# A change to a kernel

A Trainium2 kernel in raw Bass. Each change is traced through the code before it is run; then its result is given, and at the end why.

## The inputs

From the reference program:

~~~python
D_MODEL = 1024
BATCH = 1
SEQ = 256
DEPTH = 2
FOX_HEADS = 4
FOX_HEAD_DIM = 64
MOBA_HEADS = 4
MOBA_HEAD_DIM = 64
MOBA_BLOCK = 256
MOBA_TOPK = 3
MOBA_Q_CHUNK = 32
MLA_HEADS = 8
MLA_NOPE_DIM = 64
MLA_ROPE_DIM = 32
MLA_V_DIM = 64
MLA_Q_RANK = 256
MLA_KV_RANK = 128
ROPE_THETA = 10000.0
T5_BUCKETS = 32
T5_MAX_DISTANCE = 128
Q_BLOCK = 128
D_FF = -(-8 * D_MODEL // (3 * 256)) * 256
RMS_EPS = 1e-6
FOX_W = FOX_HEADS * FOX_HEAD_DIM
MOBA_W = MOBA_HEADS * MOBA_HEAD_DIM
MLA_W = MLA_HEADS * MLA_V_DIM
MIX_WIDTH = FOX_W + MOBA_W + MLA_W
IN_SIZES = (FOX_W, FOX_W, FOX_W, FOX_HEADS, MOBA_W, MOBA_W, MOBA_W, MLA_Q_RANK, MLA_KV_RANK, MLA_ROPE_DIM)
IN_WIDTH = 3 * FOX_W + FOX_HEADS + 3 * MOBA_W + MLA_Q_RANK + MLA_KV_RANK + MLA_ROPE_DIM
DEPTH_2 = 4
CHUNK = 64
N_MIXERS = 3
NORM_EPS = 1e-6
N_SUBLAYER_NORMS = 6
HG_EXPAND = 128
HG_HEADS = D_MODEL // HG_EXPAND
HG_F_DIM = HG_HEADS * HG_EXPAND
HG_V_DIM = D_MODEL // HG_HEADS
HG_BLOCK = 16
HG_MID = HG_BLOCK // 2
def setup_inputs(seed=0):
    out = dict(first_inputs(seed))
    for name, value in second_inputs(seed + 1).items():
        if name != "x":
            out[name + "_2"] = value
    return out
def setup_inputs(seed=0):
    import zlib
    import numpy as np
    out = dict(_drawn_inputs(seed))
    spreads = {}
    factors = {}
    for name, (base, spread) in spreads.items():
        noise = np.random.default_rng([zlib.crc32(name.encode()), seed]).standard_normal(out[name].shape)
        drawn = base * np.exp(spread * noise) if base else spread * noise
        out[name] = __import__('jax').numpy.asarray(drawn.astype(out[name].dtype))
    for name, factor in factors.items():
        out[name] = (out[name] * factor).astype(out[name].dtype)
    return out
~~~

## The kernel

This version passes the check below. Parts that the changes do not touch are left out, as marked.

~~~python
from contextlib import ExitStack, contextmanager
import numpy as np
import concourse.bass as bass
from concourse import mybir
F32 = mybir.dt.float32
F32R = mybir.dt.float32r
U32 = mybir.dt.uint32
ALU = mybir.AluOpType
ACT = mybir.ActivationFunctionType
AXX = mybir.AxisListType.X
P = 128
S = 256
NT = S // P
D = 1024
# ... lines 15 to 47 left out
POOL_ORDER = (3, 2, 1, 0)
# ... lines 49 to 99 left out
    def step(self, name, sem=None, by=1):
        sem = sem or self.own
        key = sem.name
        self.count[key] = self.count.get(key, 0) + by
        if name:
            self.table[name] = (sem, self.count[key], tuple(i for i, _, _ in self.loops))
        return by
# ... lines 107 to 110 left out
    def at(self, name, back=0):
        if name not in self.table:
            return 1
        sem, value, where = self.table[name]
        mine = {i: reg for i, reg, _ in self.loops}
        for i in where:
            if i not in mine:
                value += (self.trips[i] - 1) * self.per.get((i, sem.name), 0)
        if back:
            value -= back * self.per.get((self.loops[-1][0], sem.name), 0)
        for i in where:
            if i in mine:
                value = mine[i] * self.per.get((i, sem.name), 0) + value
        return value
    def units(self, value, which, ring=None):
# ... lines 126 to 134 left out
        before, r, n = dict(self.count), self.r, self.n
# ... lines 136 to 145 left out
def program(nc, A, out, table, per, trips):
    ctx = ExitStack()
    with ctx:
# ... lines 149 to 157 left out
        h_both = sb("h_both", [P, KD, 2, S], F32R)
        h_hi, h_lo = (h_both[:, :, i, :] for i in range(2))
        a_hi = sb("a_hi", [P, 3, S], F32R)
        a_lo = sb("a_lo", [P, 3, S], F32R)
# ... lines 162 to 169 left out
        at = [0]
# ... lines 171 to 183 left out
        B = [ctx.enter_context(nc.psum_tensor(f"B{i}", [P, 512], F32)) for i in range(4)]
        Yt = ctx.enter_context(nc.psum_tensor("Y", [P, NT, D], F32))
        B += [Yt[:, i // 2, (i % 2) * 512:(i % 2) * 512 + 512] for i in range(4)]
        B = [b[:, :] for b in B]
# ... lines 188 to 196 left out
        unit_multiplied = sem("unit_multiplied")
# ... lines 198 to 208 left out
        def shape3(v, k):
            return v.rearrange("p (k n) -> p k n", k=k)
# ... lines 211 to 234 left out
        at[0] = 0
# ... lines 236 to 252 left out
        at[0] = 0
# ... lines 254 to 259 left out
        dpT = m([3, P])
        dstat = m([4, 32])
        o_hi = [a_hi[:, 0:2, :]] + [h_hi[:, 2 * u:2 * u + 2, :] for u in range(1, 4)]
        o_lo = [a_lo[:, 0:2, :]] + [h_lo[:, 2 * u:2 * u + 2, :] for u in range(1, 4)]
        lamrow = m([4, HD])
        lam2 = m([16])
        diff_row = m([S])
        do = xn
        at[0] = 0
        band = m([4, S + P])
        pu = m([4, NT, CH])
        rows_c, ident_c = tmp[:, 0:P], tmp[:, P:P + 8]
        bucket = tmp[:, 3 * P:3 * P + T5_W]
        rows_v, rows_w = (xn[:, 1, i * P:i * P + P] for i in range(2))
        EARLY_DIRECT, EARLY_SUMMED = 3, (4, 5, 6, 7)
        def half_columns(v, g):
            return v.rearrange("p (a b) -> p a b", a=2)[:, :, g * (v.shape[1] // 4):(g + 1) * (v.shape[1] // 4)]
        def cols(w, c0, n):
            return w[:, c0:c0 + n].rearrange("(k p) n -> p k n", p=P)
        def wrows(w, r0, k):
            return w[r0:r0 + k * P, :].rearrange("(k p) n -> p k n", p=P)
        hgrn_units = [(g * D + c * CH) for c in range(4) for g in ((1, 0, 2, 3) if c else (2, 3, 1, 0))]
# ... lines 282 to 303 left out
        def wide(p, tag):
            return folded(p) and tag in ("second", "loop")
# ... lines 306 to 314 left out
        def job_number(p, place, i):
            before = sum(len(j) for j in FFN_JOBS[0].values()) if p == "F1" else 0
# ... lines 317 to 327 left out
        def _(sp):
            st = steps(sp, output_stored)
            def load(src, k=KD):
# ... lines 331 to 334 left out
                sp.dma_start(shape3(raw[slot][:, 0:k * n], k) if k > 1 else raw[slot][:, 0:n], src)\
# ... lines 336 to 338 left out
            def ada_unit(l, third, k):
                load(A["w_ada"][l][k * P:k * P + P, third * ADA_W:third * ADA_W + ADA_W], 1)
# ... lines 341 to 345 left out
            def ffn(p, wgu, wdn):
                def jobs(place):
                    for n, (what, i) in enumerate(jobs_of(p).get(place, ()), job_number(p, place, 0) or 0):
# ... lines 349 to 353 left out
                        if what == "gate":
                            c = 2 * ADA_W + D
                            src = A["w_ada"][int(p[1])][2 * i * P:2 * i * P + 2 * P, c:c + D].rearrange("(k p) n -> p k n", p=P)
                            sp.dma_start(shape3(job_raw[slot], 2), src).then_inc(job_loaded[slot], 16)
# ... lines 358 to 424 left out
            for i in range(4):
# ... lines 426 to 434 left out
                else:
                    for c in POOL_ORDER:
                        load(cols(A["pool_w_in_2"][0], c * CH, CH))
                    load(A["pool_w_group_2"][0].rearrange("g (k p) n -> p (g k) n", p=P))
                    out_rows(A["pool_w_out_2"][0], POOL_ORDER)
# ... lines 440 to 445 left out
        def _(pe):
            st = steps(pe, tensor_step, {unit_multiplied.name: RING})
            pe.sem_inc(unit_multiplied, RING)
            def mm3(o, lh, ll, rh, rl, first, last):
                pe.matmul(o, lh, rh, start=first, stop=False)
                pe.matmul(o, lh, rl, start=False, stop=False)
                return pe.matmul(o, ll, rh, start=False, stop=last)
# ... lines 453 to 461 left out
            def stationary(o, name, ready=None, kt=KD, halfway=None):
                hi, lo = unit()
                for c in range(2):
                    if halfway and c:
                        halfway()
                    for k in range(kt):
# ... lines 468 to 470 left out
                        mm = mm3(o[:, c * S:c * S + S], hi[:, s], lo[:, s], h_hi[:, k, :], h_lo[:, k, :],
                                 k == 0, k == kt - 1)
                mm.then_inc(unit_multiplied, st.step(name, unit_multiplied))
            def stationary_wide(banks, name, halfway=None):
                hi, lo = unit()
                for c in range(2):
                    if halfway and c:
                        halfway()
                    for k in range(KD):
                        s = slice(k * CH + c * P, k * CH + c * P + P)
                        pe.matmul(B[banks[c]], hi[:, s], h_both[:, k, :, :].rearrange("p a b -> p (a b)"), start=k == 0, stop=False)
                        mm = pe.matmul(B[banks[c]][:, 0:S], lo[:, s], h_hi[:, k, :], start=False, stop=k == KD - 1)
                mm.then_inc(unit_multiplied, st.step(name, unit_multiplied))
            def moving(os, name, n, lh, ll, kt, stride, halfway=None):
                hi, lo = unit()
                for t in range(NT):
                    if halfway and t:
                        halfway()
                    for c, (o, w) in enumerate(os[t]):
                        for k in range(kt):
                            s = slice(k * stride + c * 512, k * stride + c * 512 + w)
                            mm = mm3(o, lh[:, k, t * P:t * P + P], ll[:, k, t * P:t * P + P], hi[:, s], lo[:, s],
                                     k == 0, k == kt - 1)
                mm.then_inc(unit_multiplied, st.step(name, unit_multiplied))
            def into_y(name, lh, ll, first, last):
                hi, lo = unit()
                for t in range(NT):
                    mm = into_y_tile(t, hi, lo, lh, ll, first, last)
                mm.then_inc(unit_multiplied, st.step(name, unit_multiplied))
            def into_y_tile(t, hi, lo, lh, ll, first, last, follower=None, halfway=None):
                for k in range(2):
                    if halfway and k:
                        halfway()
                    for c in range(2):
# ... lines 505 to 507 left out
                        mm = mm3(B[4 + 2 * t + c], lh[:, k, t * P:t * P + P], ll[:, k, t * P:t * P + P],
                                 hi[:, s], lo[:, s], first and k == 0, last and k == 1)
# ... lines 510 to 514 left out
            def into_y_pair(p, names, parts, first, last, before, between=0):
                units = []
                for t in range(NT):
                    for i, (lh, ll) in enumerate(parts):
# ... lines 519 to 523 left out
                        mm = into_y_tile(t, *units[i], lh, ll, first and i == 0, last and i == 1, follower)
# ... lines 525 to 595 left out
            def by_tokens(o, n):
                def work(w, t, ready, part=None, ks=range(KD)):
                    hi, lo = w
                    out = o[:, t * n:t * n + n]
                    for k in ks:
# ... lines 601 to 603 left out
                        if part == "rounded":
                            pe.matmul(out, h_hi[:, k, rows_of], hi[:, s], start=k == 0, stop=False)
                            mm = pe.matmul(out, h_lo[:, k, rows_of], hi[:, s], start=False, stop=False)
                        elif part == "rest":
                            mm = pe.matmul(out, h_hi[:, k, rows_of], lo[:, s], start=False, stop=k == KD - 1)
                        else:
                            mm = mm3(out, h_hi[:, k, rows_of], h_lo[:, k, rows_of], hi[:, s], lo[:, s], k == 0, k == KD - 1)
                    return mm
                return work
            def stationary_half(o, w, c, name=None):
                hi, lo = w
                for k in range(KD):
                    s = slice(k * CH + c * P, k * CH + c * P + P)
                    mm = mm3(o[:, c * S:c * S + S], hi[:, s], lo[:, s], h_hi[:, k, :], h_lo[:, k, :], k == 0, k == KD - 1)
                if name:
                    mm.then_inc(unit_multiplied, st.step(name, unit_multiplied))
            def moving_half(o, w, t, name=None):
                hi, lo = w
                for k in range(KD):
                    s = slice(k * CH, k * CH + CH)
                    mm = mm3(o[:, t * CH:t * CH + CH], h_hi[:, k, t * P:t * P + P], h_lo[:, k, t * P:t * P + P],
# ... lines 625 to 627 left out
            def ffn(p, after=lambda c: None):
# ... lines 629 to 643 left out
                def down(tag, prev, back, first):
                    pe.wait_ge(vector_step, st.at(f"{p}.{prev}.act", back))
                    into_y(f"{p}.{tag}.down", a_hi, a_lo, first, False)
# ... lines 647 to 649 left out
                (first_pair_folded if folded(p) else first_pair)\
                    (p, ((by_tokens(B[0], CH), f"{p}.first.gate"), (by_tokens(B[1], CH), f"{p}.first.up")))
                if folded(p):
                    def halfway():
                        pe.wait_ge(scalar_step, st.at(f"{p}.first.silu"))
                        spread_inverse(p, B[2])
                    stationary_wide(GATE_BANKS, f"{p}.second.gate", halfway)
                else:
                    pe.wait_ge(scalar_step, st.at(f"{p}.first.silu"))
                    stationary(B[0], f"{p}.second.gate")
                pe.wait_ge(vector_step, st.at(f"{p}.first.mul"))
# ... lines 661 to 664 left out
                mm.then_inc(tensor_step, st.step(f"{p}.first.turned"))
                if folded(p):
                    pe.wait_ge(scalar_step, st.at(f"{p}.inverse.ev"))
                    stationary_wide(UP_BANKS, f"{p}.second.up")
                else:
                    stationary(B[1], f"{p}.second.up")
                down("second", "first", 0, True)
# ... lines 672 to 684 left out
                into_y_pair(p, (f"{p}.last.down", f"{p}.end.down"), ((a_hi, a_lo), (h_hi, h_lo)), False, True,
                            last_inputs)
            def mixer1(l):
                p = f"M{l}"
                first = st.r
                def take(e):
                    st.r = first + MIX_LOADS[l].index(e)
                    return unit()
                def at(e):
                    st.r = first + MIX_LOADS[l].index(e)
                first_pair(p, ((by_tokens(B[0], CH), f"{p}.c_q"), (by_tokens(B[1], CH), f"{p}.c_kv")), l == 0)
                at("v_f")
                moving([[(B[2 + t][:, 0:CH + 4], CH + 4)] for t in range(NT)], f"{p}.v_f", CH + 4, h_hi, h_lo, KD, CH + 4)
# ... lines 698 to 710 left out
                moving([[(B[1], 512), (B[2][:, 0:256], 256)], [(B[3], 512), (B[2][:, 256:512], 256)]],
                       f"{p}.uq", 768, a_hi, a_lo, 2, 768)
# ... lines 713 to 719 left out
                moving([[(B[0], 512)], [(B[4], 512)]], f"{p}.ukv0", 512, a_hi[:, 2:3, :], a_lo[:, 2:3, :], 1, 512)
                pe.wait_ge(scalar_step, st.at(f"{p}.uq.ev"))
                at("ukv1")
                moving([[(B[5], 512)], [(B[1], 512)]], f"{p}.ukv1", 512, a_hi[:, 2:3, :], a_lo[:, 2:3, :], 1, 512)
# ... lines 724 to 756 left out
                def values(j):
                    kind, h = HEADS[j]
                    pe.wait_ge(scalar_step, st.at(f"{p}.pT{j}"))
                    if j % 4 == 0 and j:
                        pe.wait_ge(vector_step, st.at(f"{p}.ob{j // 4 - 1}"))
                    if j == 12:
                        pe.wait_ge(scalar_step, st.at(f"{p}.v_m.ev"))
                    v, c = (vc, h) if kind == "mla" else (vfm, h + 4 * (kind == "moba"))
                    for t in range(NT):
                        for k in range(t + 1):
                            mm = pe.matmul(B[3][:, t * CH + (j % 4) * HD:t * CH + (j % 4) * HD + HD],
                                           pT[:, j % 2, (t + k) * P:(t + k) * P + P], v[:, k, c * HD:c * HD + HD],
                                           start=k == 0, stop=k == t)
                    mm.then_inc(tensor_step, st.step(f"{p}.o{j}"))
# ... lines 771 to 790 left out
                def out_unit(w, u, t):
                    return into_y_tile(t, *w, h_hi[:, 2 * u:2 * u + 2, :], h_lo[:, 2 * u:2 * u + 2, :], u == 0, False)
# ... lines 793 to 835 left out
                for s in range(19):
# ... lines 837 to 841 left out
                    if s >= 3:
                        values(s - 3)
# ... lines 844 to 856 left out
                into_y_pair(p, (f"{p}.out3", f"{p}.out1"), [(h_hi[:, 2 * u:2 * u + 2, :], h_lo[:, 2 * u:2 * u + 2, :]) for u in (3, 1)],
# ... lines 858 to 867 left out
            def hgrn(p):
# ... lines 869 to 872 left out
                def moving_unit(u, e, c, halfway=None):
                    if c:
                        pe.wait_ge(st.sem_of(f"{p}.{e}{c - 1}.ev"), st.at(f"{p}.{e}{c - 1}.ev"))
                    moving([[(B[u][:, t * CH:t * CH + CH], CH)] for t in range(NT)], f"{p}.{e}{c}", CH, h_hi, h_lo, KD, CH, halfway)
# ... lines 877 to 941 left out
                def out_pair(u):
# ... lines 943 to 947 left out
                    into_y_pair(p, (f"{p}.out{u}", f"{p}.out{u + 1}"),
                                [(h_hi[:, 2 * v:2 * v + 2, :], h_lo[:, 2 * v:2 * v + 2, :]) for v in (u, u + 1)],
# ... lines 950 to 966 left out
            def diff(p):
# ... lines 968 to 999 left out
                def values(j):
                    h, t = divmod(j, 2)
                    pe.wait_ge(scalar_step, st.at(f"{p}.pT{j}"))
                    if j % 4 == 0:
                        pe.wait_ge(scalar_step, st.at(f"{p}.v{j // 4}.ev"))
                        if j:
                            pe.wait_ge(scalar_step, st.at(f"{p}.osq{j // 4 - 1}"))
                    o = B[3][:, t * CH + h % 2 * P:t * CH + h % 2 * P + P]
                    for k in range(t + 1):
                        mm = pe.matmul(o, dpT[:, t + k, :], dv[:, k, h * P:h * P + P], start=k == 0, stop=k == t)
                    mm.then_inc(tensor_step, st.step(f"{p}.o{j}"))
# ... lines 1011 to 1045 left out
                for s in range(19):
# ... lines 1047 to 1056 left out
                    if s >= 3:
                        values(s - 3)
# ... lines 1059 to 1066 left out
            def pooling(p):
                first, second, third, fourth = POOL_ORDER
                def banded(g):
                    pe.wait_ge(scalar_step, st.at(f"{p}.p{g}.ev"))
                    for c in range(2):
                        u = lambda t: pu[:, g, t, c * P:c * P + P]
                        pe.matmul(B[g][:, c * S:c * S + S], u(0), band[:, g, 0:S], start=True, stop=False)
                        mm = pe.matmul(B[g][:, c * S + P:c * S + S], u(1), band[:, g, S:S + P], start=False, stop=True)
                    mm.then_inc(tensor_step, st.step(f"{p}.pooled{g}"))
                first_pair_folded(p, ((by_tokens(B[first], CH), f"{p}.p{first}"), (by_tokens(B[second], CH), f"{p}.p{second}")))
# ... lines 1077 to 1089 stand in the diff
                        for k in range(2):
                            s = slice((2 * g + k) * CH + c * P, (2 * g + k) * CH + c * P + P)
                            mm = mm3(B[g][:, c * S:c * S + S], hi[:, s], lo[:, s], h_hi[:, 2 * g + k, :],
                                     h_lo[:, 2 * g + k, :], k == 0, k == 1)
                    if g != POOL_ORDER[-1]:
                        mm.then_inc(tensor_step, st.step(f"{p}o.tr{g}"))
                g = POOL_ORDER[-1]
                mm.then_inc(unit_multiplied, st.step(f"{p}o.tr{g}", unit_multiplied))
                for n in (0, 2):
                    pair = POOL_ORDER[n:n + 2]
                    into_y_pair(p, [f"{p}.out{v}" for v in pair],
                                [(h_hi[:, 2 * v:2 * v + 2, :], h_lo[:, 2 * v:2 * v + 2, :]) for v in pair], n == 0, n == 2,
                                lambda t, i: None if t else pe.wait_ge(vector_step, st.at(f"{p}o.h{pair[i]}")))
            def bias_rows():
                pe.wait_ge(gpsimd_step, st.at("t5.lhs"))
# ... lines 1105 to 1165 left out
        def _(act):
            st = steps(act, scalar_step)
            def hi(n):
                act.wait_ge(unit_loaded[st.r % RING], st.units(16 * (st.r // RING + 1), 0, RING))
                act.wait_ge(unit_multiplied, st.units(st.n + 1, 1))
                act.activation(w_hi[st.n % RING][:, 0:n], raw[st.r % RING][:, 0:n], ACT.Copy).then_inc(unit_rounded, 1)
                st.r += 1
                st.n += 1
            def copy(out, in_, scale=1.0):
                return act.activation(out, in_, ACT.Copy, scale=scale)
# ... lines 1176 to 1215 left out
            def move_inverse(p, out, bank):
                act.wait_ge(tensor_step, st.at(f"{p}.inverse"))
                copy(out, bank[:, 0:S]).then_inc(scalar_step, st.step(f"{p}.inverse.ev"))
            def to_h(p, t, a=None, b=None):
                a, b = gains(p) if a is None else (a, b)
                n = part_of(p)
                for g in range(KD // n):
# ... lines 1223 to 1225 left out
                    for k in range(n * g, n * g + n):
                        i = act.activation(h_hi[:, k, t * P:t * P + P], turned_bank(p, t, k), ACT.Identity,
                                           scale=a(k), bias=b(k) if b else 0.0)
                    i.then_inc(scalar_step, st.step(f"{p}.hh{t}.{g}"))
            def ffn(p, lead, after=lambda c: None):
                def move_low(p, tag, which, banks):
                    for c in range(2):
                        mm = copy(low_part[:, c * S:c * S + S], B[banks[c]][:, S:2 * S])
                    mm.then_inc(scalar_step, st.step(f"{p}.{tag}.{which}_low"))
                def body(tag, prev, before=True):
# ... lines 1236 to 1251 left out
                    if folded(p) and not before:
                        act.wait_ge(tensor_step, st.at(f"{p}.inverse"))
                        copy(inverse_row, B[2][:, 0:S]).then_inc(scalar_step, st.step(f"{p}.inverse.ev"))
# ... lines 1255 to 1262 left out
                    act.activation(a_hi[:, 0:2, :].rearrange("p a b -> p (a b)"), tmp[:, 2 * S:4 * S] if before else B[6], ACT.Copy)\
                        .then_inc(scalar_step, st.step(f"{p}.{tag}.ahi"))
                body("first", None, False)
                body("second", "first")
                after(1)
                if jobs_of(p):
                    prev = "second"
# ... lines 1270 to 1283 left out
                act.activation(h_hi[:, 0:2, :], shape3(tmp[:, 2 * S:4 * S], 2), ACT.Copy)\
# ... lines 1285 to 1294 left out
            def mixer1(l):
                p = f"M{l}"
                first = st.r - 2
                def hi_of(e):
                    st.r = first + MIX_LOADS[l].index(e)
# ... lines 1300 to 1302 left out
                copy(lat[:, :, 0:CH], shape3(B[0], 2)).then_inc(scalar_step, st.step(f"{p}.c_q.ev"))
                hi_of("q_f")
                act.wait_ge(unit_multiplied, st.at(f"{p}.c_kv"))
                copy(lat[:, :, CH:CH + 160], shape3(B[1], 2)[:, :, CH - 160:CH]).then_inc(scalar_step, st.step(f"{p}.c_kv.ev"))
# ... lines 1307 to 1311 left out
                for t in range(NT):
                    copy(lat[:, t, 416:420], B[2 + t][:, CH:CH + 4]).then_inc(scalar_step, st.step(f"{p}.gates.ev"))
                hi_of("uq")
                for t in range(NT):
                    copy(vfm[:, t, 0:CH], B[2 + t][:, 0:CH]).then_inc(scalar_step, st.step(f"{p}.v_f.ev"))
# ... lines 1317 to 1323 left out
                for k in range(3):
                    i = act.activation(a_hi[:, k, :], B[4 + k // 2][:, (k % 2) * S:(k % 2) * S + S], ACT.Copy,
# ... lines 1326 to 1329 left out
                copy(qf[0:HD, 0:4:2, :], shape3(B[0][0:HD, :], 2), scale=HD ** -0.5)
                copy(qf[HD:P, 1:4:2, :], shape3(B[0][HD:P, :], 2), scale=HD ** -0.5).then_inc(scalar_step, st.step(f"{p}.q_f.ev"))
# ... lines 1332 to 1334 left out
                copy(q[:, 0, 0:512], B[1])
                copy(q[:, :, 512:768], shape3(B[2], 2)).then_inc(scalar_step, st.step(f"{p}.uq.ev"))
                hi_of("k_f")
                act.wait_ge(tensor_step, st.at(f"{p}.F"))
                for h in range(4):
                    r = SUM_ROWS[h]
                    a, b = (HD, 96) if h % 2 == 0 else (0, 32)
                    copy(qf[a:a + 1, h, :], B[6][r:r + 1, 0:S])
                    copy(kf[b:b + 1, h, :], B[6][r:r + 1, 0:S], scale=-1.0).then_inc(scalar_step, st.step(f"{p}.F.ev"))
                hi_of("q_m")
                hi_of("k_m")
                def move_turned(j):
# ... lines 1347 to 1349 left out
                    copy(pT[:, j % 2, :], B[2][:, 0:P + S]).then_inc(scalar_step, st.step(f"{p}.pT{j}"))
# ... lines 1351 to 1357 left out
                def move_queries(g):
                    act.wait_ge(tensor_step, st.at(f"{p}.ctq{g}"))
                    copy(qcT[0:MLA_QK, 2 * g:2 * g + 2, :], shape3(B[6][0:MLA_QK, :], 2)).then_inc(scalar_step, st.step(f"{p}.cq{g}"))
# ... lines 1361 to 1365 left out
                def group_to_h(kind):
# ... lines 1367 to 1369 left out
                    for k in range(a // P, b // P):
                        i = act.activation(h_hi[:, k, :], B[group_banks(kind)[(k - a // P) // 2]][:, (k % 2) * S:(k % 2) * S + S],
                                           ACT.Copy, scale=col[:, C_GROUP + k:C_GROUP + k + 1])
                    i.then_inc(scalar_step, st.step(f"{p}.ohh.{kind}"))
                for s in range(19):
                    if s == 2:
                        act.wait_ge(unit_multiplied, st.at(f"{p}.q_m"))
                        copy(qm[:, :, :], shape3(B[4], 2), scale=HD ** -0.5).then_inc(scalar_step, st.step(f"{p}.q_m.ev"))
                    if s in (3, 5, 7, 9):
                        move_queries(s // 2 - 1)
                    if s == 9:
                        act.wait_ge(unit_multiplied, st.at(f"{p}.v_m"))
                        copy(vfm[:, :, CH:2 * CH], shape3(B[4], 2)).then_inc(scalar_step, st.step(f"{p}.v_m.ev"))
# ... lines 1383 to 1405 left out
                st.r = first + len(MIX_LOADS[l])
                hi(LEAD)
            def hgrn(p):
# ... lines 1409 to 1416 left out
                def values(c):
                    if c == 0:
                        act.wait_ge(gpsimd_step, st.at(f"{p}.rs"))
                    act.wait_ge(unit_multiplied, st.at(f"{p}.v{c}"))
                    by_token(hv[:, :, c * CH:c * CH + CH], B[2]).then_inc(scalar_step, st.step(f"{p}.v{c}.ev"))
                    if c:
                        follow()
# ... lines 1424 to 1447 left out
                def turn_keys(c):
# ... lines 1449 to 1451 left out
                    copy(f(ksT), B[3 if c == 3 else 7][:, 0:2 * P]).then_inc(scalar_step, st.step(f"{p}.ksT{c}"))
# ... lines 1453 to 1457 left out
                def turned(g):
                    for t in range(NT):
                        act.wait_ge(tensor_step, st.at(f"{p}o.tr{t}.{g}"))
                        for k in range(4 * g, 4 * g + 4):
                            i = act.activation(h_hi[:, k, t * P:t * P + P], B[hgrn_bank(t, g)][:, (k % 4) * P:(k % 4) * P + P],
                                               ACT.Identity, scale=col[:, C_GN + int(p[0]) // 3:C_GN + int(p[0]) // 3 + 1])
                        i.then_inc(scalar_step, st.step(f"{p}o.hh{t}.{g}"))
                values(0)
                gate(0)
                move_inverse(p, hgrn_row, B[4])
                for c in range(4):
# ... lines 1469 to 1474 left out
                    if c:
                        values(c)
# ... lines 1477 to 1484 left out
            def diff(p):
# ... lines 1486 to 1488 left out
                def move_turned(j):
# ... lines 1490 to 1494 left out
                    copy(dpT[:, t:2 * t + 1, :].rearrange("p a b -> p (a b)"), B[6 if j < 12 else 2][:, s]).then_inc(scalar_step, st.step(f"{p}.pT{j}"))
# ... lines 1496 to 1504 left out
                def squares(u):
                    act.wait_ge(tensor_step, st.at(f"{p}.o{4 * u + 3}"))
                    copy(do[:, :, u * CH:u * CH + CH], shape3(B[3], 2)).then_inc(scalar_step, st.step(f"{p}.oc{u}"))
# ... lines 1508 to 1510 left out
                def to_out(u):
# ... lines 1512 to 1514 left out
                    act.activation(o_hi[u], shape3(B[(7, 7, 0, 1)[u]], 2), ACT.Identity,
# ... lines 1516 to 1540 left out
                    elif s in (9, 11, 12, 15):
                        hi(2 * D)
                squares(3)
                hi(LEAD)
                to_out(3)
            def pooling(p):
                def values(u):
                    act.wait_ge(unit_multiplied, st.at(f"{p}.p{u}"))
                    by_token(pu[:, u], B[u]).then_inc(scalar_step, st.step(f"{p}.p{u}.ev"))
                def to_group(g):
                    act.wait_ge(tensor_step, st.at(f"{p}.pooled{g}"))
                    copy(h_hi[:, 2 * g:2 * g + 2, :], shape3(B[g], 2)).then_inc(scalar_step, st.step(f"{p}.pth{g}"))
                first, second, third, fourth = POOL_ORDER
                act.wait_ge(gpsimd_step, st.at(f"{p}.rs"))
                values(first)
                hi(KD * CH)
# ... lines 1557 to 1570 stand in the diff
                        i = act.activation(h_hi[:, k, :], B[g][:, (k % 2) * S:(k % 2) * S + S], ACT.Identity,
                                           scale=col[:, C_PSCALE + k:C_PSCALE + k + 1])
                    i.then_inc(scalar_step, st.step(f"{p}o.hh{g}"))
                hi(2 * D)
                rest_out()
            for dst, src in ((rows_c[0:8, :], A["c"].rearrange("a (k p) -> (a k) p", p=P)), (ident_c[0:8, :], A["K_ident"][0:8, 0:8])):
                act.dma_start(dst, src).then_inc(c_loaded, st.step("c.loaded", c_loaded, 16))
            for dst, src in ((lat[0:32, 0, 0:4], A["t5_table"]), (ident[:, :], A["K_ident"]), (bucket[0:33, :], A["K_bucket"][0:33, :])):
# ... lines 1579 to 1582 left out
            copy(col[:, 0:27], B[2][:, 0:27])
            copy(col[:, C_BIAS:C_BIAS + 2 * KD], B[2][:, 27:43]).then_inc(scalar_step, st.step("L0.col"))
# ... lines 1585 to 1591 left out
            for h in range(4):
                copy(t5_rows[h // 2][:, h % 2, :], B[h][:, 0:T5_W]).then_inc(scalar_step, st.step("t5.ev"))
# ... lines 1594 to 1602 left out
            def between_chunks(c):
                if c == 1:
                    act.wait_ge(tensor_step, st.at("L1.T"))
                    copy(col[:, 0:27], B[2][:, 0:27]).then_inc(scalar_step, st.step("L1.col"))
                elif c == 2:
                    act.wait_ge(tensor_step, st.at("V.T"))
                    copy(col[:, C_SUB:C_SUB + 96], B[3][:, 0:96]).then_inc(scalar_step, st.step("V.col"))
                    act.wait_ge(tensor_step, st.at("W.T"))
                    copy(col[:, C_LB:C_LB + 43], B[2][:, 0:43]).then_inc(scalar_step, st.step("W.col"))
# ... lines 1612 to 1633 left out
        def _(dve):
# ... lines 1635 to 1637 left out
            def lo_part(a, b):
                s = st.n % RING
                return dve.tensor_tensor(w_lo[s][:, a:b], raw[st.r % RING][:, a:b], w_hi[s][:, a:b].bitcast(F32), ALU.subtract)
# ... lines 1641 to 1647 left out
            def lo(n):
                dve.wait_ge(unit_rounded, st.units(st.n + 1, 1))
                s = st.n % RING
                dve.tensor_tensor(w_lo[s][:, 0:n], raw[st.r % RING][:, 0:n], w_hi[s][:, 0:n].bitcast(F32),
                                          ALU.subtract).then_inc(unit_split, st.step("", unit_split))
                st.r += 1
                st.n += 1
# ... lines 1655 to 1657 left out
            def tt(o, a, b, op):
                return dve.tensor_tensor(o, a, b, op)
            def spread(row, parts, k=2):
                return row[parts, :].unsqueeze(1).to_broadcast([parts.stop - parts.start, k, S])
# ... lines 1662 to 1721 left out
            def to_h_part(p, t, g, a=None, b=None):
# ... lines 1723 to 1732 left out
                    for k in range(n * g, n * g + n):
                        o, h = h_lo[:, k, t * P:t * P + P], h_hi[:, k, t * P:t * P + P].bitcast(F32)
                        if modulated(p):
                            i = dve.scalar_tensor_tensor(o, part(k), a(k), xn[:, t, k * P:k * P + P], ALU.mult, ALU.subtract)
                        elif b:
                            i = dve.tensor_tensor(o, tmp[:, k * P:k * P + P], h, ALU.subtract)
                        else:
                            i = dve.scalar_tensor_tensor(o, part(k), a(k), h, ALU.mult, ALU.subtract)
                    i.then_inc(vector_step, st.step(f"{p}.h{t}.{g}"))
            def ffn(p, lead, after=lambda c: None):
# ... lines 1743 to 1768 left out
                def scaled(tag):
                    if folded(p):
                        dve.wait_ge(unit_multiplied, st.at(f"{p}.{tag}.gate"))
                        if tag == "second":
# ... lines 1773 to 1775 left out
                        tt(shape3(gate_scaled, 2), shape3(gate_scaled if wide(p, tag) else B[0], 2),
                           inverse_row.unsqueeze(1).to_broadcast([P, 2, S]), ALU.mult)\
                            .then_inc(vector_step, st.step(f"{p}.{tag}.scaled"))
                def body(tag, prev, before=True, c=0):
# ... lines 1780 to 1797 left out
                    tt(flat(a_lo[:, 0:2, :]), tmp[:, 2 * S:4 * S] if before else B[6], flat(a_hi[:, 0:2, :].bitcast(F32)), ALU.subtract)\
                        .then_inc(vector_step, st.step(f"{p}.{tag}.act"))
                body("first", None, False)
                body("second", "first", True, 1)
                after(1)
                if jobs_of(p):
                    prev = "second"
# ... lines 1805 to 1821 left out
                tt(h_lo[:, 0:2, :], shape3(tmp[:, 2 * S:4 * S], 2), h_hi[:, 0:2, :].bitcast(F32), ALU.subtract)\
# ... lines 1823 to 1832 left out
            def mac(p, third, k, o):
                if k == 0:
                    dve.wait_ge(bias_loaded, st.at(f"{p}.bias{third}"))
                dve.wait_ge(unit_loaded[st.r % RING], st.units(16 * (st.r // RING + 1), 0, RING))
                dve.wait_ge(unit_split, st.units(st.r + RING, 0))
                dve.scalar_tensor_tensor(o, raw[st.r % RING][:, 0:ADA_W], col[:, C_C + k:C_C + k + 1], o,
                                                 ALU.mult, ALU.add).then_inc(unit_split, st.step(f"{p}.acc{third}", unit_split))
# ... lines 1840 to 1899 left out
            def mixer1(l):
                p = f"M{l}"
                first = st.r - 2
                def at(e):
                    st.r = first + MIX_LOADS[l].index(e)
# ... lines 1905 to 1914 left out
                heads = lambda dst, b, name: (
                    ts(dst[0:HD, 0:4:2, :], shape3(b[0:HD, :], 2), 1.0, None),
                    ts(dst[HD:P, 1:4:2, :], shape3(b[HD:P, :], 2), 1.0, None).then_inc(vector_step, st.step(name)))
# ... lines 1918 to 1927 left out
                for k in range(3):
                    i = dve.scalar_tensor_tensor(a_lo[:, k, :], B[4 + k // 2][:, (k % 2) * S:(k % 2) * S + S],
                                                 col[:, C_QLAT + k:C_QLAT + k + 1], a_hi[:, k, :].bitcast(F32),
                                                 ALU.mult, ALU.subtract)
# ... lines 1932 to 1962 left out
                def move_keys(g):
                    dve.wait_ge(tensor_step, st.at(f"{p}.ctk{g}"))
                    ts(kcT[0:MLA_QK, 2 * g:2 * g + 2, :], shape3(B[7][0:MLA_QK, :], 2), 1.0, None).then_inc(vector_step, st.step(f"{p}.ck{g}"))
# ... lines 1966 to 1979 left out
                def group_to_h(kind):
                    n, a, b = GROUPS[kind]
                    dve.wait_ge(scalar_step, st.at(f"{p}.ohh.{kind}"))
                    for k in range(a // P, b // P):
                        i = dve.scalar_tensor_tensor(h_lo[:, k, :], B[group_banks(kind)[(k - a // P) // 2]][:, (k % 2) * S:(k % 2) * S + S],
                                                     col[:, C_GROUP + k:C_GROUP + k + 1], h_hi[:, k, :].bitcast(F32), ALU.mult, ALU.subtract)
# ... lines 1986 to 2044 left out
                st.r = first + len(MIX_LOADS[l])
                lo(LEAD)
            def hgrn(p):
# ... lines 2048 to 2051 left out
                def forget(c):
# ... lines 2053 to 2057 left out
                    tt(hf, shape3(B[0], 2), spread(hgrn_row, slice(0, P)), ALU.mult).then_inc(vector_step, st.step(f"{p}.f{c}.ev"))
# ... lines 2059 to 2065 left out
                def sums_of(c):
# ... lines 2067 to 2075 left out
                    tt(blocks(hd), blocks(hb), blocks(hb)[:, :, HB // 2:HB // 2 + 1].to_broadcast(full), ALU.subtract)
# ... lines 2077 to 2082 left out
                    tt(gaps.rearrange("p a (i j) -> p a i j", i=NHB), after.unsqueeze(3).to_broadcast(grid),
                       after.unsqueeze(2).to_broadcast(grid), ALU.subtract).then_inc(vector_step, st.step(f"{p}.gaps{c}"))
                    tt(blocks(hl), blocks(hb)[:, :, HB - 1:HB].to_broadcast(full), blocks(hb), ALU.subtract)
                    dve.wait_ge(vector_step, st.at(f"{p}.gaps{c}"))
                    ts(flat(gaps), flat(gaps), 0.0, None, ALU.min).then_inc(vector_step, st.step(f"{p}.dl{c}"))
                def products(c):
                    i = c % 2
                    dve.wait_ge(unit_multiplied, st.at(f"{p}.q{c}"))
                    tt(hq, shape3(B[1], 2), spread(hgrn_row, slice(0, P)), ALU.mult).then_inc(vector_step, st.step(f"{p}.q{c}.ev"))
# ... lines 2092 to 2126 left out
                def gated(c):
                    dve.wait_ge(scalar_step, st.at(f"{p}.osq{c}"))
                    tt(ho[:, :, c * CH:c * CH + CH], shape3(B[1 if c == 3 else 5], 2), hg[:, :, c * CH:c * CH + CH], ALU.mult)\
# ... lines 2130 to 2144 left out
                def turned(g):
                    gn = col[:, C_GN + layer:C_GN + layer + 1]
                    for t in range(NT):
                        dve.wait_ge(scalar_step, st.at(f"{p}o.hh{t}.{g}"))
                        for k in range(4 * g, 4 * g + 4):
                            i = dve.scalar_tensor_tensor(h_lo[:, k, t * P:t * P + P], B[hgrn_bank(t, g)][:, (k % 4) * P:(k % 4) * P + P],
                                                         gn, h_hi[:, k, t * P:t * P + P].bitcast(F32), ALU.mult, ALU.subtract)
# ... lines 2152 to 2180 left out
            def diff(p):
# ... lines 2182 to 2190 left out
                def move_keys(u):
                    dve.wait_ge(unit_multiplied, st.at(f"{p}.k{u}"))
                    b = B[0 if u == 0 else 2]
                    tt(dk[0:HD, 4 * u:4 * u + 4:2, :], shape3(b[0:HD, :], 2), spread(diff_row, slice(0, HD)), ALU.mult)
                    tt(dk[HD:P, 4 * u + 1:4 * u + 4:2, :], shape3(b[HD:P, :], 2), spread(diff_row, slice(HD, P)), ALU.mult)\
                        .then_inc(vector_step, st.step(f"{p}.k{u}.ev"))
                def move_queries(u):
                    dve.wait_ge(unit_multiplied, st.at(f"{p}.q{u}"))
                    dve.scalar_tensor_tensor(dq[:, 2 * u:2 * u + 2, :], shape3(B[2 if u == 0 else 1], 2), HD ** -0.5,
# ... lines 2200 to 2205 left out
                tt(lam2[:, 4:5], lam2[:, 3:4], lam2[:, 2:3], ALU.subtract)
# ... lines 2207 to 2242 left out
                def to_out(u):
                    dve.wait_ge(scalar_step, st.at(f"{p}.ohh{u}"))
                    dve.scalar_tensor_tensor(o_lo[u], shape3(B[(7, 7, 0, 1)[u]], 2), col[:, C_SUBS:C_SUBS + 1],
                                             o_hi[u].bitcast(F32), ALU.mult, ALU.subtract).then_inc(vector_step, st.step(f"{p}.oh{u}"))
# ... lines 2247 to 2265 left out
                        maxima(s)
                    if s in (8, 12):
                        to_out(s // 4 - 2)
                sums(3)
                to_out(2)
                normed(3)
                to_out(3)
                lo(LEAD)
            def pooling(p):
                def to_group(g):
                    dve.wait_ge(scalar_step, st.at(f"{p}.pth{g}"))
                    tt(h_lo[:, 2 * g:2 * g + 2, :], shape3(B[g], 2), h_hi[:, 2 * g:2 * g + 2, :].bitcast(F32), ALU.subtract)\
                        .then_inc(vector_step, st.step(f"{p}.pt{g}"))
                def to_out(g):
                    dve.wait_ge(scalar_step, st.at(f"{p}o.hh{g}"))
                    for k in (2 * g, 2 * g + 1):
                        i = dve.scalar_tensor_tensor(h_lo[:, k, :], B[g][:, (k % 2) * S:(k % 2) * S + S],
                                                     col[:, C_PSCALE + k:C_PSCALE + k + 1],
                                                     h_hi[:, k, :].bitcast(F32), ALU.mult, ALU.subtract)
                    i.then_inc(vector_step, st.step(f"{p}o.h{g}"))
                first, second, third, fourth = POOL_ORDER
                for _ in range(3):
# ... lines 2288 to 2295 stand in the diff
                to_out(second)
                to_out(third)
                to_out(fourth)
                lo(2 * D)
                rest_out()
            lb = lambda i: col[:, C_LB + 8 * i:C_LB + 8 * i + 8]
            mx, sm = xn[:, 0, 0:8], xn[:, 0, 8:16]
            def lower_bounds_in():
# ... lines 2304 to 2309 left out
                for i in range(4):
                    tt(lb(i), lb(i), mx, ALU.subtract).then_inc(vector_step, st.step("lb.in"))
            def lower_bounds():
# ... lines 2313 to 2330 left out
                tt(v(0), lb(0), lb(0), ALU.subtract)
                tt(v(1), sm, lb(0), ALU.subtract)
# ... lines 2333 to 2375 left out
        def _(pool):
# ... lines 2377 to 2394 left out
            def unshifted(p, t):
                _, b = gains(p)
                for g in range(4):
                    pool.wait_ge(scalar_step, st.at(f"{p}.hh{t}.{g}"))
                    for k in (2 * g, 2 * g + 1):
                        i = pool.tensor_scalar(xn[:, t, k * P:k * P + P], h_hi[:, k, t * P:t * P + P].bitcast(F32), b(k), 0.0,
                                               ALU.subtract, ALU.add)
# ... lines 2402 to 2422 left out
            def acc_bias(third, l, o):
                pool.memset(o, 0.0).then_inc(gpsimd_step, st.step(f"M{l}.zero{third}"))
                pool.wait_ge(gpsimd_step, st.at(f"M{l}.zero{third}"))
                pool.dma_start(o[0:1, :], A["b_ada"][l:l + 1, third * ADA_W:third * ADA_W + ADA_W])\
                    .then_inc(bias_loaded, st.step(f"M{l}.bias{third}", bias_loaded, 16))
# ... lines 2428 to 2440 left out
            def mixer1(l):
# ... lines 2442 to 2466 left out
                for h in range(2):
                    c = SUM_ROWS[h]
                    pool.tensor_tensor(logf[:, :, c:c + 33:32], ft[:, 0, :, h:4:2], ft[:, 1, :, h:4:2], ALU.subtract)\
# ... lines 2470 to 2475 left out
                for tag, v, heads in (("q", qlat, MLA_H), ("k", None, 1)):
# ... lines 2477 to 2491 left out
                    pool.tensor_tensor(o1, r[0], r[1], ALU.subtract)
# ... lines 2493 to 2666 left out
~~~

## The check

Each version is built for the chip and then run in the instruction-level simulator with its race detector on. The run must end, and the outputs must be finite and agree with the reference within bounds. A version can fail by a data race, a semaphore race, a deadlock, NaN or inf, wrong values, a read of memory that it has not written, or a refusal by the build. The simulator fills memory that was never written with NaN and refuses most reads of bytes that still belong to an earlier tile.

## Change 1, to the kernel above

~~~diff
--- before.py
+++ after.py
@@ -1077,13 +1077,12 @@
                 tokens = lambda u: moving([[(B[u][:, t * CH:t * CH + CH], CH)] for t in range(NT)], f"{p}.p{u}", CH, h_hi, h_lo, KD, CH)
                 tokens(third)
                 pe.wait_ge(vectors_loaded, st.at(f"{p}.const"))
-                banded(first)
-                banded(second)
+                for g in (first, second, third):
+                    banded(g)
                 tokens(fourth)
                 hi, lo = unit()
                 for g in POOL_ORDER:
-                    if g == third:
-                        banded(third)
+                    if g == second:
                         banded(fourth)
                     pe.wait_ge(vector_step, st.at(f"{p}.pt{g}"))
                     for c in range(2):
@@ -1557,14 +1556,13 @@
                 values(second)
                 hi(2 * D)
                 values(third)
-                act.wait_ge(unit_multiplied, st.at(f"{p}.p{fourth}"))
-                values(fourth)
                 to_group(first)
                 to_group(second)
+                to_group(third)
                 hi(2 * D)
-                to_group(third)
+                values(fourth)
+                hi(2 * D)
                 to_group(fourth)
-                hi(2 * D)
                 for g in POOL_ORDER:
                     act.wait_ge(st.sem_of(f"{p}o.tr{g}"), st.at(f"{p}o.tr{g}"))
                     for k in (2 * g, 2 * g + 1):
@@ -2288,8 +2286,8 @@
                     lo(KD * CH)
                 to_group(first)
                 to_group(second)
+                to_group(third)
                 lo(2 * D)
-                to_group(third)
                 to_group(fourth)
                 to_out(first)
                 lo(2 * D)
~~~

### Trace

1. Hunks in order.
 - PE: `banded(first)`, `banded(second)` become a loop over `first, second, third` before `tokens(fourth)`; inside the group loop `banded(fourth)` moves to `g == second`. Touches banks B[3], B[2], B[1], B[0], `tensor_step`, `pu`, `band`.
 - ACT: a wait on `p{fourth}` goes, `to_group(first/second/third)` now precede `values(fourth)`, and the `hi(2 * D)` calls shift. Touches `h_hi`, `pu`, `w_hi`, `scalar_step`.
 - DVE: `to_group(third)` moves ahead of `lo(2 * D)`. Touches `h_lo`, `w_lo`.

2. With `POOL_ORDER = (3, 2, 1, 0)`, first=3, second=2, third=1, fourth=0. PE order is now p3 and p2 (first pair), p1, pooled3, pooled2, pooled1, p0, group 3, pooled0, group 2, group 1, group 0. The order of `unit_multiplied` steps is unchanged. Those of `tensor_step` are renumbered through `st.step`, and waiters look them up by name.

3. Do the unit counts still agree? ACT has five `hi` calls in this stage before and after, all of 2048 columns (`KD * CH` = 8*256, `2 * D` = 2048). DVE's number of `lo` calls is unchanged too. No slot index shifts.

4. Can the new order hang? ACT `values(1)` waits for p1, which PE issues with no need of pooled work. `to_group(3)`, `to_group(2)` and `to_group(1)` wait for pooled3, pooled2 and pooled1; `banded(1)` waits for `p1.ev`, already posted. DVE then does its three `to_group` calls and the `lo`, which waits for the `hi` that ACT issues after its own `to_group(1)`. `values(0)` waits for p0, which PE reaches after `banded(1)`. PE's group 3 needs pt3; `banded(0)` needs `p0.ev`; ACT's `to_group(0)` needs pooled0; group 0 needs pt0. The printed edges form no cycle. RING and the body of `unit()` are left out, so exact slot release is not fully visible.

5. Are the banks ordered? `banded(1)` writes B[1] after `p1.ev`, when ACT has moved p1 out. Group 1 rewrites B[1] after pt1, which DVE posts after ACT's pth1, so both readers are done. B[0] likewise: `p0.ev`, pooled0, pth0, pt0. `pu[:, g]` is separate per g. The bank hazards close with `pe.wait_ge(vector_step, st.at(f"{p}.pt{g}"))`.

6. Who still reads `h_hi` when `to_group` writes it? `copy(h_hi[:, 2 * g:2 * g + 2, :], shape3(B[g], 2))` overwrites slabs 6:8 for g=3, 4:6 for g=2, 2:4 for g=1. `tokens` is `moving(..., h_hi, h_lo, KD, CH)`, whose loop reads `lh[:, k, t * P:t * P + P]` for k = 0..7 and both t. Thus `tokens(fourth)` reads all eight slabs, 2 through 7 included.

7. Is there an edge from `tokens(0)` to those writes? Formerly ACT ran `act.wait_ge(unit_multiplied, st.at(f"{p}.p{fourth}"))` and `values(fourth)`, which waits for the same p0, before any `to_group`. The explicit wait was a duplicate, but the moved `values(fourth)` was the other carrier. Now `to_group(3)` waits only for pooled3, which PE posts before `tokens(0)` begins; pooled2 and pooled1 are earlier than it as well. The first wait for p0 on ACT comes after all three writes.

8. Could the reverse order be guaranteed? `tokens(0)` waits in `unit()` for its split weights, whose DVE `lo` lies in the loop of three before any `to_group`. No wait for pth or pt precedes it. The Trainium skill's architecture page states that engines are parallel and that unsynchronised access to the same memory is a hazard. So ACT writes `h_hi` slabs 6, 7, then 4, 5, then 2, 3 while PE may be streaming them as stationary operands, unordered.

9. Same for `h_lo`: DVE's `to_group(3)` writes `h_lo[:, 6:8, :]` after pth3, with no p0 edge, against `ll[:, k, ...]` in `tokens(0)`. Previously pth3 carried p0's completion through ACT's queue; that transitive edge is gone.

10. Weighing: the schedule makes progress and banks are guarded, but `h_hi` and `h_lo` have an unordered read and write on every schedule. The values of p0 would also be mixed with pooled data whenever the write lands first; the missing ordering is met before that comparison. Forecast: a data race between PE's `tokens(fourth)` and ACT's `to_group(first)`.

Verdict before the run: it fails with a data race (chance of passing: 3 in 100).

### Result

The version failed with a data race.

~~~text
RaceCondition: Single-core race (core 0)
READ(h_both) without proper synchronization with prior op WRITE(h_both) which is Activation instruction #1247, but this READ is only synchronized with Activation instructions through #1245.
Prior Instruction I-15270 : ACT Activation wait:S[tensor_step]>=335 out=[dt.float32r@h_both_set+2048:[[4096, 128], [512, 2], [1, 256]]] in=[dt.float32@B2_set:[[512, 128], [1, 512]], 0, 1, 0] func=ActivationFunctionType.Copy  update:S[scalar_step]++1
Current Instruction I-10362 :  PE Matmult out=[dt.float32@B0_set:[[512, 128], [1, 256]]] in=[dt.float32r@w_hi0_set+1024:[[2080, 128], [1, 256]], dt.float32r@h_both_set+2048:[[4096, 128], [1, 128]]] start_tensor_calc=False stop_tensor_calc=False tile_size=(128, 128) tile_position=(0, 0) 
Prior Instruction Traceback:
  File 
~~~

## Trying a fix

Steps 6 and 7 found this. Activation #1247 copies B2 to `h_both` at 2048, slabs 4 and 5: `to_group(second)`. The matmul into B0 reads slab 4 there for `tokens(fourth)`. ACT needs the deleted p0 wait before its first `to_group`; step 9's DVE writes follow.

~~~diff
--- before.py
+++ after.py
@@ -1557,4 +1557,5 @@
                 hi(2 * D)
                 values(third)
+                act.wait_ge(unit_multiplied, st.at(f"{p}.p{fourth}"))
                 to_group(first)
                 to_group(second)
~~~

Every `to_group` copy on ACT now follows the last read by `tokens(fourth)`, and DVE inherits that order through `pth`. Hanging is the main risk: PE reaches p0 after `banded(third)`, which needs only `p1.ev`, posted before the wait, and p0's split comes from DVE's earlier loop. No printed cycle appears. Banks, unit counts and slot order stay as they were. Left-out slot code remains a small risk, so passing is likely. Chance of passing: 92 in 100.

The patched version passed the check.

The run confirms that one wait on ACT orders the reported pair and that the schedule ends; the patched version was not run on a chip. It cures the fault and keeps the earlier `banded(third)` and the later `values(fourth)`. It gives up the overlap of the first three `to_group` calls with `tokens(fourth)`. The forecast's "p0's split comes from DVE's earlier loop" rests on left-out lines. No other printed place needs mending.

## Why change 1 failed

Bytes of an operand buffer may be overwritten only after the last matmul that reads their old values has finished; after the change nothing ordered the write in the message after `tokens(fourth)`. Before the change, the p0 wait on ACT stood before every `to_group` and protected these lines. Here the write came first, so p0 would take pooled data. The Trainium skill's architecture page calls unsynchronised access to the same memory a hazard, so p0 could be wrong on a chip too.

The trace in hindsight. Steps 6 and 7 decided it, and they hold. Step 10 forecast the right kind of failure, but its pair, with "ACT's `to_group(first)`", is not the one reported: the message shows `to_group(second)`. The group 3 write to slabs 6 and 7 is equally unordered but unreported. The five `hi` calls and the slab numbers recount correctly. Step 8's place for the `lo` of p0 and step 4's pairing of DVE's `lo` with an ACT `hi` rested on left-out code that sets how many units are split ahead, as step 4's unit release rested on `RING`. The failing run got as far as p0, and the patched version ran to the end, so the absence of a hang that step 4 argued is borne out there with the p0 wait added. The `h_lo` race of step 9 was not reported; in the patched version DVE's writes are ordered after p0 through `pth`.

To carry over. When a copy that overwrites an operand buffer moves earlier on its engine, check that it is still ordered after the last matmul that reads the old bytes, by a wait on its own engine or through another engine's, as DVE's writes are through `pth`. Count also a wait carried inside a moved helper such as `values(fourth)`.
